# A change to a kernel

A Trainium2 kernel in Tile for eight cores. Each change is traced through the code before it is run; then its result is given, and at the end why.

## The inputs

From the reference program:

~~~python
D_MODEL = 1024
BATCH = 1
SEQ = 128
DEPTH = 1
DEC_BATCH = 1
DEC_SEQ = 1024
PAST_LEN = 128
GRID_W = 64
RWKV_WIDTH = D_MODEL // 2
HEAD_SIZE = 64
RWKV_HEADS = RWKV_WIDTH // HEAD_SIZE
CONV_WIDTH = D_MODEL - RWKV_WIDTH
CONV_GROUPS = 8
DECAY_LORA = 64
AAA_LORA = 64
GATE_LORA = 128
D_FF = 4 * D_MODEL
RWKV_SPLITS = (RWKV_WIDTH, RWKV_WIDTH, RWKV_WIDTH, DECAY_LORA, DECAY_LORA, AAA_LORA, AAA_LORA, GATE_LORA)
RWKV_OFFSETS = [int(o) for o in np.cumsum(RWKV_SPLITS)[:-1]]
RWKV_COLS = int(sum(RWKV_SPLITS))
IN_COLS = RWKV_COLS + 3 * CONV_WIDTH
NORM_EPS = 1e-6
GN_EPS = HEAD_SIZE * 1e-5
kernel_name = "hybrid_rwkv7_shortconv_diffusion_step"
_first_inputs = setup_float32
_narrow_inputs = setup_float32
~~~

## The kernel

This version passes the check below. Parts that the changes do not touch are left out, as marked.

~~~python
import math
import ml_dtypes
import numpy as np
import concourse.bass as bass
import concourse.tile as tile
from concourse import mybir
F32 = mybir.dt.float32
BF = mybir.dt.bfloat16
F16 = mybir.dt.float16
AL = mybir.AluOpType
AF = mybir.ActivationFunctionType
ALL = [list(range(8))]
ES = math.exp(-0.5)
X8 = ("core_a", "core_b", "hbm")
def input_shard_spec():
    spec = {}
    for n in ("w0_f", "w0_b", "a0_f", "a0_b", "k_k", "k_a", "ln_x_w", "ln_x_b"):
        spec[n] = (None, X8)
    for n in ("w_w2_f", "w_w2_b", "w_a2_f", "w_a2_b", "w_g2", "conv_w"):
# ... lines 20 to 24 left out
def _consts():
# ... lines 26 to 32 left out
    def add(name, a):
# ... lines 34 to 42 left out
    same = (p[:, None] // 64 == c[None, :] // 64).astype(np.float32)
    add("id", np.eye(128))
    add("i64", (q[:, None] == j[None, :]))
    add("mk0", np.concatenate([lt, le, lt, le, gt], 1))
    add("mk1", np.concatenate([gt, ge, gt, ge, lt], 1))
    pc, cc = p[:, None], c[None, :]
    add("t0", np.concatenate([same * (pc <= cc), same * (pc < cc), same * (pc > cc)], 1))
    add("t1", np.concatenate([same * (pc >= cc), same * (pc > cc), same * (pc < cc)], 1))
    add("cent", np.eye(128) - same / 64.0)
    add("blk", same / 64.0)
    return np.concatenate(cols, 1).astype(ml_dtypes.bfloat16), parts
def kernel(tc, ins, outs):
    nc = tc.nc
    V, S, P, T = nc.vector, nc.scalar, nc.gpsimd, nc.tensor
    pid = nc.partition_id()
    NT = 9
# ... lines 59 to 62 left out
    with es:
        P0 = es.enter_context(tc.tile_pool(name="p0", bufs=1))
        BIG = es.enter_context(tc.tile_pool(name="big", bufs=1))
        PSC = [contextlib.ExitStack()]
        PSP = [PSC[0].enter_context(tc.tile_pool(name="ps", bufs=8, space=bass.MemoryType.PSUM))]
        def bank(dt=F32, n=512):
            return PSP[0].tile([128, n], dt, name="bank", tag="bank")
        def psum_pool(name, bufs):
            PSC[0].close()
            PSC[0] = contextlib.ExitStack()
            PSP[0] = PSC[0].enter_context(tc.tile_pool(name=name, bufs=bufs, space=bass.MemoryType.PSUM))
        warmt = P0.tile([1, 8], F32, name="warmt")
        V.memset(warmt[:], 0.0)
        cs_raw = P0.tile([128, 2, 8], BF, name="cs_raw")
        nc.sync.dma_start(out=cs_raw[:, 0, :], in_=ins["c"][0, :].rearrange("(p j) -> p j", j=8))
        nc.scalar.dma_start(out=cs_raw[:, 1, :], in_=ins["c_ctx"][:].rearrange("(p j) -> p j", j=8))
        S.activation(warmt[:], warmt[:], AF.Tanh)
        x_sb = BIG.tile([128, NT, 1024], BF, name="x_sb", offset=0)
        hT = BIG.tile([128, 8, TOK], BF, name="hT", offset=18432)
        w_in = BIG.tile([128, 8, 480], BF, name="w_in", offset=36864)
# ... lines 83 to 88 stand in the diff
        ctab = nc.inline_tensor(cnp, name="ctab")
# ... lines 90 to 101 stand in the diff
        ident = cst("id")
        V.memset(w_in[:, :, 0:96], 0.0)
        NR = 35
        CKK, CKA, CRK, CLW, CLB, CML, CMR, CMV, CCV, CA0, CN2, CCG, CFG = 0, 1, 2, 3, 4, 5, 6, 7, 8, 11, 12, 20, 28
        NR = 36
# ... lines 107 to 135 stand in the diff
            lds(prm[rr:rr + 1, 0:64], ins[nm][0:1, :])
        lds(prm[CRK:CRK + 1, 0:64], ins["r_k"][0])
        lds(prm[CCV:CCV + 3, 64:128], ins["conv_w"][0])
        lds(prm[CN2:CN2 + 8, :], ins["norm2_g"][0].rearrange("(a b) -> a b", b=128))
        lds(prm[CCG:CCG + 8, 64:128], ins["conv_gain"][0].rearrange("(a b) -> a b", b=64))
        lds(prm[CFG:CFG + 8, :], ins["final_g"][:].rearrange("(a b) -> a b", b=128))
        lds(C[:, 192:CW], ctab[:, 192:CW])
        wg2 = P0.tile([128, 64], BF, name="wg2")
        lds(wg2[:], ins["w_g2"][0])
        s0r = P0.tile([64, 128], BF, name="s0r")
# ... lines 146 to 211 stand in the diff
                pb = bank()
                for k in range(nt):
# ... lines 214 to 220 stand in the diff
        pp = bank(BF, 1024)
        T.transpose(pp[:, 0:NR], prm[:], ident[0:NR, 0:NR])
        T.transpose(pp[64:128, 64:72], prm[0:8, 0:64], ident[0:8, 0:8])
        pc = P0.tile([128, NR], F32, name="pc")
        V.tensor_copy(pc[:, 5:NR], pp[:, 5:NR])
        V.tensor_copy(pc[0:64, 0:5], pp[0:64, 0:5])
        V.tensor_copy(pc[64:128, 0:5], pp[64:128, 64:69])
        def col(i):
            return pc[:, i:i + 1]
        omu = P0.tile([128, 3], F32, name="omu")
        hmu = P0.tile([128, 3], F32, name="hmu")
        V.tensor_scalar(omu[:], pc[:, CML:CML + 3], -1.0, 1.0, AL.mult, AL.add)
        V.tensor_scalar(hmu[:], pc[:, CML:CML + 3], 0.5, None, AL.mult)
        hka = P0.tile([128, 3], F32, name="hka")
        V.tensor_scalar(hka[:, 0:1], col(CKA), 0.5, None, AL.mult)
        V.tensor_scalar(hka[:, 1:2], col(CKA), -0.5, 1.0, AL.mult, AL.add)
        V.tensor_scalar(hka[:, 2:3], col(CA0), 0.5, None, AL.mult)
        A2c = contextlib.ExitStack()
        A2 = A2c.enter_context(tc.tile_pool(name="a2", bufs=1))
        def big(name, dt=BF, sh=None, tag=None):
            return A2.tile(sh or [128, TOK], dt, name=name, tag=tag or name)
        zh = [big("zh0", sh=[128, 1186]), big("zh1", sh=[128, 1186])]
        for z in zh:
            P.memset(z[:], 0.0)
        stmp = [big("stmp0"), big("stmp1")]
        def padv(z, np_):
            return (z[np_, 0:1056].rearrange("p (r c) -> p r c", c=66), z[np_, 1056:1186])
        def mixed(c0, M, mi, out, np_, zi, after):
# ... lines 249 to 251 left out
            for gi, (t0, n) in enumerate(GR):
# ... lines 253 to 256 left out
                if gi < 2:
                    g8 = slice(gi * 8, gi * 8 + 8)
                    S.activation(zs[:, g8, 1:65], pb[np_, :].rearrange("p (r c) -> p r c", c=64),
                                 AF.Copy, scale=hmu[np_, mi:mi + 1])
                    V.tensor_tensor(so[:, g8, :], zs[:, g8, 0:64], zs[:, g8, 2:66], AL.add)
                else:
                    S.activation(zp[:, 1:129], pb[np_, 0:128], AF.Copy, scale=hmu[np_, mi:mi + 1])
                    V.tensor_tensor(st[np_, 1024:1152], zp[:, 0:128], zp[:, 2:130], AL.add)
                V.scalar_tensor_tensor(out[np_, t0:t0 + n], pb[np_, 0:n], omu[np_, mi:mi + 1],
                                       st[np_, t0:t0 + n], AL.mult, AL.add)
                after(slice(t0, t0 + n), pb, n)
                yield
        zl = big("zl")
        for _ in mixed(0, 96, 0, zl, slice(0, 96), 0, lambda sl, pb, n: S.activation(zl[0:16, sl], zl[0:16, sl], AF.Tanh)):
            pass
        wl = big("wl", tag="a")
        al = big("al", tag="b")
        gl = big("gl")
        with tc.collective(replica_groups=ALL, shared_outs=[wl[:], al[:], gl[:]], sems=3) as cc:
            n0 = cc.remote_dma_broadcast_einops(wl[:], zl[0:16], remote_sem=cc.sems[0], repeat="R p f -> S (R p) f")
            n1 = cc.remote_dma_broadcast_einops(al[:], zl[32:48], remote_sem=cc.sems[1], repeat="R p f -> S (R p) f")
            S.activation(zl[64:80], zl[64:80], AF.Tanh, scale=0.5)
            V.tensor_scalar(zl[64:80], zl[64:80], 0.5, 0.5, AL.mult, AL.add)
            n2 = cc.remote_dma_broadcast_einops(gl[:], zl[64:80], remote_sem=cc.sems[2], repeat="R p f -> S (R p) f")
            cc.wait_inc(cc.sems[0], n0, acquire=[wl[:]])
            cc.wait_inc(cc.sems[1], n1, acquire=[al[:]])
            cc.wait_inc(cc.sems[2], n2, acquire=[gl[:]])
        rk = big("rk")
        kT = big("kT", tag="c")
# ... lines 286 to 305 stand in the diff
            V.tensor_copy(kT[0:64, sl], rk[64:128, sl])
            V.tensor_copy(kT[64:128, sl], rk[64:128, sl])
            V.tensor_scalar(kraw[:, sl], kT[:, sl], nkk[:], None, AL.mult)
            pk = bank()
            for k in range(nt):
                T.matmul(pk[:, k:k + 1], lhsT=sqk[64:128, k * 128:(k + 1) * 128], rhs=ones[64:128, 0:1], start=True, stop=True)
            V.tensor_scalar(nk[:, tl], pk[:, 0:nt], 1e-12, None, AL.add)
            P.tensor_tensor(nk[:, tl], nk[:, tl], mhalf[:, tl], AL.pow)
# ... lines 314 to 320 stand in the diff
            V.tensor_tensor(nkh[:, 1, tl], nk[:, tl], nkh[:, 0, tl], AL.subtract)
            pb = bank()
            for k in range(nt):
                for q in range(2):
                    T.matmul(pb[:, k * 128:(k + 1) * 128], lhsT=nkh[:, q, i0 + k:i0 + k + 1].to_broadcast([128, 128]), rhs=ident,
                             start=(q == 0), stop=(q == 1))
            V.tensor_tensor(kkT[:, sl], pb[:, 0:nt * 128], kraw[:, sl], AL.mult)
        sw = big("sw", F16, [128, 1186], tag="f")[:, 0:TOK].rearrange("p (i x) -> p i x", x=128)
        asg = big("asg", tag="d")
        kd = big("kd")
        kaT = big("kaT")
        KR = big("KR", BF, [128, TOK])
        DR = big("DR", BF, [128, 18, 3, 64])
        kt, be, ke, bee = big("kt"), big("be"), big("ke"), big("bee", tag="stmp1")
        late = {}
# ... lines 336 to 342 stand in the diff
            E1c = E1.rearrange("p (c t) -> p c t", t=64)
            sl = slice(i0 * 128, (i0 + nt) * 128)
            c0, c1 = 2 * i0, 2 * (i0 + nt)
            kka(gi)
            yield
            pb = bank()
            for k in range(nt):
                i = i0 + k
                T.matmul(pb[:, k * 128:(k + 1) * 128], lhsT=wl[:, i * 128:(i + 1) * 128], rhs=lw[:, 0, :], start=True, stop=False)
                T.matmul(pb[:, k * 128:(k + 1) * 128], lhsT=ones[0:1, 0:128], rhs=w0r[:], start=False, stop=True)
            S.activation(sw[:, i0:i0 + nt, :], pb[:, 0:n].rearrange("p (a b) -> p a b", b=128), AF.Tanh, scale=0.5)
            V.tensor_scalar(sw[:, i0:i0 + nt, :], sw[:, i0:i0 + nt, :], 0.5, 0.5, AL.mult, AL.add)
            pb = bank()
            T.matmul(pb[:, 0:n], lhsT=lw[:, 1, :], rhs=al[:, sl], start=True, stop=True)
            S.activation(asg[:, sl], pb[:, 0:n], AF.Tanh, bias=hka[:, 2:3], scale=0.5)
            V.tensor_scalar(kd[:, sl], asg[:, sl], hka[:, 0:1], hka[:, 1:2], AL.mult, AL.add)
            V.tensor_scalar(asg[:, sl], asg[:, sl], -0.5, -0.5, AL.mult, AL.add)
            V.tensor_tensor(kd[:, sl], kd[:, sl], kT[:, sl], AL.mult)
            yield
            kkb(gi)
            V.tensor_tensor(kaT[:, sl], kkT[:, sl], asg[:, sl], AL.mult)
            yield
            for kind in range(3):
                pb = bank()
                for k in range(nt):
                    for d in range(2):
                        tri = cst("t%d" % d)[:, kind * 128:(kind + 1) * 128]
                        T.matmul(pb[64 * d:64 * d + 64, k * 128:(k + 1) * 128], lhsT=sw[:, i0 + k, 64 * d:64 * d + 64],
                                 rhs=tri, start=True, stop=True)
                if kind == 0:
                    S.activation(E2, pb[:, 0:n], AF.Exp, scale=ES)
                    S.activation(E1, pb[:, 0:n], AF.Exp, scale=-ES)
# ... lines 375 to 377 left out
                elif kind == 1:
                    S.activation(E0, pb[:, 0:n], AF.Exp, scale=-ES)
                else:
                    S.activation(Ee, pb[:, 0:n], AF.Exp, scale=-ES)
                yield
            V.tensor_tensor(KR[:, sl], kkT[:, sl], E0, AL.mult)
            V.tensor_tensor(ke[:, sl], kd[:, sl], Ee, AL.mult)
            V.tensor_tensor(bee[:, sl], kaT[:, sl], Ee, AL.mult)
            for d in range(2):
                hs = slice(64 * d, 64 * d + 64)
                P.tensor_tensor(DR[hs, c0:c1, 0, :], cst("i64")[hs].unsqueeze(1).to_broadcast([64, c1 - c0, 64]),
                                E1c[hs, :, (63 if d == 0 else 0):(64 if d == 0 else 1)].to_broadcast([64, c1 - c0, 64]), AL.mult)
            if "pr" not in late:
                late["pr"] = big("pr", tag="stmp0")
# ... lines 392 to 409 stand in the diff
        rcv = P0.tile([128, 8, 144], BF, name="rcv")
        HP = [slice(0, 64), slice(64, 128)]
        wo = P0.tile([128, 8, 1024], BF, name="wo")
        xT = P0.tile([128, 8, 144], BF, name="xT")
        mod2 = P0.tile([128, 4, 8, 2], F32, name="mod2")
        mexp = P0.tile([128, 4, 8, 144], BF, name="mexp")
        G1 = P0.tile([128, 576], BF, name="G1")
        G2 = P0.tile([128, 576], BF, name="G2")
        def par(ap, i0, nb, h):
            return ap.rearrange("p (i h t) -> p i h t", h=2, t=64)[:, i0:i0 + nb, h, :]
        def side_mod():
            pm2 = bank()
            for b in range(4):
                for j in range(8):
                    T.matmul(pm2[:, 2 * b:2 * b + 2], lhsT=wm2[:, j, b * 128:(b + 1) * 128], rhs=cs[:, j, :], start=(j == 0), stop=(j == 7))
            row2 = P0.tile([128, 4, 2], F32, name="row2")
            V.tensor_tensor(row2[:], pm2[:, 0:8].rearrange("p (b v) -> p b v", v=2), g1c[:, 10:14].unsqueeze(2).to_broadcast([128, 4, 2]), AL.add)
            with tc.collective(replica_groups=ALL, shared_outs=[mod2[:]], sems=1) as cc:
                n = cc.remote_dma_broadcast_einops(mod2[:].rearrange("p q (u b) v -> p (q u) (b v)", b=4), row2[:].rearrange("p b v -> p (b v)"),
                                                   remote_sem=cc.sems[0], repeat="R p f -> S p R f")
                cc.wait_inc(cc.sems[0], n, acquire=[mod2[:]])
# ... lines 431 to 438 stand in the diff
            V.tensor_scalar(mod2[:, 2], mod2[:, 2], 1.0, None, AL.add)
            for v in range(2):
                V.tensor_tensor(mod2[:, 2, :, v], mod2[:, 2, :, v], pc[:, CN2:CN2 + 8], AL.mult)
            for q in range(4):
                P.tensor_copy(mexp[:, q, :, 0:128], mod2[:, q, :, 0:1].to_broadcast([128, 8, 128]))
                P.tensor_copy(mexp[:, q, :, 128:144], mod2[:, q, :, 1:2].to_broadcast([128, 8, 16]))
            for _ in range(6):
                yield
            for g in range(2):
                pb = bank(BF, 1024)
                for k in range(4):
                    m = g * 4 + k
                    T.transpose(pb[:, k * 144:k * 144 + 128], xo[:, 0, m * 128:(m + 1) * 128], ident)
                    T.transpose(pb[:, k * 144 + 128:k * 144 + 144], xo[0:16, 1, m * 128:(m + 1) * 128], ident[0:16, 0:16])
                S.copy(xT[:, g * 4:g * 4 + 4, :], pb[:, 0:576].rearrange("p (m t) -> p m t", t=144))
                yield
        def side_conv():
            hc = big("hc", tag="rT")
            u = big("u", BF, [128, 1186], tag="f")
            P.memset(u[:], 0.0)
            us, up = padv(u, slice(64, 128))
            for gi, (t0, n) in enumerate(GR):
# ... lines 461 to 464 left out
                if gi < 2:
                    V.tensor_tensor(us[:, gi * 8:gi * 8 + 8, 1:65], pb[64:128, :].rearrange("p (r c) -> p r c", c=64),
# ... lines 467 to 473 left out
            for gi, (t0, n) in enumerate(GR):
                pb = bank()
                for w in range(3):
                    rhs = us[:, gi * 8:gi * 8 + 8, w:w + 64] if gi < 2 else up[:, w:w + 128]
                    T.matmul(pb[64:128, 0:n], lhsT=dcv[64:128, w, :], rhs=rhs, start=(w == 0), stop=(w == 2))
                if gi < 2:
                    V.tensor_tensor(send[64:128, gi * 4:gi * 4 + 4, 0:128], pb[64:128, :].rearrange("p (r c) -> p r c", c=128),
# ... lines 481 to 485 left out
            with tc.collective(replica_groups=ALL, shared_outs=[rcv[64:128]], sems=1) as cc:
                n = cc.remote_dma_broadcast_einops(rcv[64:128], send[64:128], remote_sem=cc.sems[0], rearrange="R p S f -> S p R f")
                cc.wait_inc(cc.sems[0], n, acquire=[rcv[64:128]])
            for j in range(4):
                t = BIG.tile([128, 8, 1024], BF, name="w1_%d" % j, offset=4096 + 16384 * j)
                P.tensor_copy(t[64:128, 0:8:4, 0:1], send[64:128, 0:2, 143:144])
# ... lines 492 to 494 left out
            for (i0, nb) in ((8, 1), (0, 8)):
                o0, n = i0 * 64, nb * 64
# ... lines 497 to 499 left out
                for h in range(2):
                    T.matmul(pbn[HP[h], 0:n], lhsT=rkcb[:].to_broadcast([128, 64]), rhs=par(late['pr'][:], i0, nb, h), start=True, stop=True)
                    T.matmul(pgx[HP[h], 0:n], lhsT=wg2[:], rhs=par(gl[:], i0, nb, h), start=True, stop=True)
                    V.tensor_tensor(G2[HP[h], sl].rearrange("p (k t) -> p k t", t=64),
                                    pbn[HP[h], 0:n].rearrange("p (k t) -> p k t", t=64), par(vT[0:64, :], i0, nb, h), AL.mult)
                yield
                S.activation(G1[:, sl], pgx[:, 0:n], AF.Copy, scale=col(CLW))
                V.scalar_tensor_tensor(G2[:, sl], G2[:, sl], col(CLB), pgx[:, 0:n], AL.add, AL.mult)
                yield
            for _ in range(4):
# ... lines 510 to 512 left out
            S.activation(sq2[64:128], rcv[64:128], AF.Square)
            pb = bank()
            for r in range(8):
                T.matmul(pb[:, 0:144], lhsT=ones[64:128, 128:256], rhs=sq2[64:128, r, :], start=(r == 0), stop=(r == 7))
            yield
            rsq(cr[64:128], pb[64:128, 0:144], epsn[64:128, 0:1])
            yield
            for r in range(8):
                V.scalar_tensor_tensor(rcv[64:128, r], rcv[64:128, r], pc[64:128, CCG + r:CCG + r + 1], cr[64:128], AL.mult, AL.mult)
                yield
        MRN = big("MRN", BF, [128, 18, 3, 64])
        MKI = {0: (0, 0), 1: (0, 1), 2: (0, 2), 7: (1, 0), 6: (1, 1), 5: (1, 2), 8: (2, 0), 3: (2, 1), 4: (2, 2)}
        MKT = {}
        def mkv(i):
            a, b = MKI[i]
            if a not in MKT:
# ... lines 529 to 535 stand in the diff
        cent = cst("cent")[0:64, 0:64]
        ps1 = bank()
        ps2 = bank()
        for i in range(NT):
            T.matmul(ps1[:, i * 64:(i + 1) * 64] if i < 8 else ps2[:, 0:64], lhsT=vT[0:64, i * 128:(i + 1) * 128],
# ... lines 541 to 546 stand in the diff
        V.tensor_copy(Sh[64:128, 15, :], ps0[64:128, 0:64])
        V.memset(Sh[0:64, 16, :], 0.0)
        V.memset(Sh[64:128, 17, :], 0.0)
        psum_pool("psw", 6)
        YB = [PSP[0].tile([128, 512], F32, name="yb%d" % g, bufs=1) for g in range(2)]
        def warm(n):
            for _ in range(n if left[0] else 0):
                T.matmul(YB[0][:, 256:512], lhsT=DR[:, 0, 2, 0:1].to_broadcast([128, 128]), rhs=C[:, 0:256], start=False, stop=False)
        for yb in YB:
            T.matmul(yb[:], lhsT=DR[:, 0, 2, 0:1].to_broadcast([128, 128]), rhs=C[:, 0:512], start=True, stop=False)
        WPc = contextlib.ExitStack()
        WP = WPc.enter_context(tc.tile_pool(name="wp", bufs=8))
# ... lines 559 to 563 left out
        def step(d, c, cn):
# ... lines 565 to 568 left out
            V.tensor_tensor(o, pb[dp, 0:64], MRN[dp, c, 2, :], AL.add)
# ... lines 570 to 572 left out
        def unit(i):
            ts_ = slice(i * 128, (i + 1) * 128)
            pt = bank(BF, 1024)
            T.transpose(pt[:, 0:128], KR[:, ts_], ident)
            T.transpose(pt[:, 128:256], ke[:, ts_], ident)
            T.transpose(pt[:, 256:384], bee[:, ts_], ident)
            TM = WP.tile([128, 512], BF, name="TM", bufs=5)
# ... lines 580 to 596 left out
            V.tensor_tensor(SN[:, :, 2, :], mkv(i)[:, :, 0:64], cst("i64").unsqueeze(1).to_broadcast([128, 2, 64]), AL.add)
# ... lines 598 to 606 left out
            for rd in range(2, 7):
                px = bank()
                for d in range(2):
                    for hp in HP:
# ... lines 611 to 618 left out
                        T.matmul(px[hp, o0 + 128:o0 + 192], lhsT=ident[hp, hp], rhs=cur[hp, d, 2, :], start=False, stop=True)
# ... lines 620 to 641 left out
            Wt = WP.tile([128, 2, 64], BF, name="Wt", bufs=5)
            pwv = pw[:, 0:256].rearrange("p (d a x) -> p d a x", d=2, a=2)
            S.copy(Wt[:], pwv[:, :, 0, :])
            S.copy(UU[:, i], pwv[:, :, 1, :])
            yield
            for h in range(2):
                hp = HP[h]
                pr3 = bank()
                for d in range(2):
                    dp = HP[d]
                    W = Wt[hp, d, :]
                    U = UU[hp, i, d, :]
# ... lines 654 to 659 left out
                V.tensor_tensor(MRN[:, 2 * i + h, :, :], pr3[:, 0:192].rearrange("p (a x) -> p a x", a=3), DR[:, 2 * i + h, :, :], AL.add)
# ... lines 661 to 674 left out
        slot = {8: (2, 0)}
        for k, i in enumerate((2, 3, 4, 5)):
            slot[i] = (0, k)
        for k, i in enumerate((0, 1, 6, 7)):
# ... lines 679 to 682 left out
        YZ = [big("yz0", sh=[128, 1186], tag="zh0"), big("yz1", sh=[128, 1186], tag="zh1"), big("yz2", tag="b")]
        yloc = set()
        def ylocal(i):
            yloc.add(i)
            g, k = slot[i]
            for h in range(2):
                hp = HP[h]
                o = YB[g][hp, k * 64:k * 64 + 64]
                for d in range(2):
                    T.matmul(o, lhsT=VT[hp, i, :], rhs=mkv(i)[hp, d, 192:256], start=(d == 0 and g == 2), stop=False)
                    T.matmul(o, lhsT=UU[hp, i, d, :], rhs=mkv(i)[hp, d, 64:128], start=False, stop=False)
# ... lines 694 to 701 left out
        def ynorm(g):
# ... lines 703 to 708 left out
            src = YB[g]
            if g == 2:
                S.copy(rbx[:, 0:n], src[:, 0:n])
                yield
                src = bank()
                T.matmul(src[:, 0:n], lhsT=cst("cent"), rhs=rbx[:, 0:n], start=True, stop=True)
            parts = (((2, 4, 0),), ((0, 2, 0), (6, 2, 2)), ((8, 1, 0),))[g]
            S.activation(sqd[:, 0:n], src[:, 0:n], AF.Square)
            for (i0, m, k0) in parts:
                V.tensor_tensor(dg[:, k0 * 64:(k0 + m) * 64], src[:, k0 * 64:(k0 + m) * 64], G1[:, i0 * 64:(i0 + m) * 64], AL.mult)
# ... lines 719 to 723 left out
            with nc.allow_low_precision("the factors multiply bf16 values"):
                rsq(yr[:], pv[0:64, 0:2 * nb], epsn[0:64, 2:3])
            yield
            pv = bank()
            for k in range(nb):
                for h in range(2):
                    T.matmul(pv[HP[h], k * 64:k * 64 + 64], lhsT=yr[:, 2 * k + h:2 * k + h + 1].to_broadcast([64, 64]),
                             rhs=ident[0:64, 0:64], start=True, stop=True)
            V.tensor_tensor(dg[:, 0:n], dg[:, 0:n], pv[:, 0:n], AL.mult)
            for (i0, m, k0) in parts:
                sl = slice(i0 * 64, (i0 + m) * 64)
                dl = slice(k0 * 64, (k0 + m) * 64)
                for h in range(2):
                    hp = HP[h]
                    if i0 < 8:
                        V.tensor_tensor(send[0:64, i0:i0 + m, 64 * h:64 * h + 64], dg[hp, dl].rearrange("p (k t) -> p k t", t=64),
                                        G2[hp, sl].rearrange("p (k t) -> p k t", t=64), AL.add)
                    else:
                        V.tensor_tensor(send[0:64, 4 * h:4 * h + 4, 128:144], dg[hp, dl].rearrange("p (k t) -> p k t", t=16),
                                        G2[hp, sl].rearrange("p (k t) -> p k t", t=16), AL.add)
        PX = big("PX", BF, [128, 6, 192], tag="d")
        def prefix():
            for e in range(5):
                pb = bank()
                for d in range(2):
                    dp = HP[d]
                    c = 10 + e if d == 0 else 5 - e
                    src = e - 1 if d == 0 else 5 - e
                    if e == 0:
                        T.matmul(pb[dp, 64:128], lhsT=MRN[dp, c, 0, :], rhs=ident[dp, dp], start=True, stop=True)
                    else:
                        T.matmul(pb[dp, 0:128], lhsT=MRN[dp, c, 0, :], rhs=PX[dp, src, 0:128], start=True, stop=True)
                        T.matmul(pb[dp, 128:192], lhsT=PX[dp, src, 64:128], rhs=MRN[dp, c, 0, :], start=True, stop=True)
                for d in range(2):
# ... lines 758 to 764 left out
                    else:
                        V.tensor_tensor(PX[dp, dst, 0:64], pb[dp, 0:64], MRN[dp, c, 2, :], AL.add)
# ... lines 767 to 770 left out
        def chain():
            px = prefix()
            todo = [3, 4]
            while todo:
# ... lines 775 to 781 left out
                if not pfx[0] and all(c in done for c in (0, 2, 4, 10, 12, 14)):
                    next(px, None)
# ... lines 784 to 791 left out
            while not pfx[0]:
                next(px, None)
# ... lines 794 to 796 left out
                dp = HP[d]
                for e in range(5):
                    T.matmul(pbs[d][dp, e * 64:e * 64 + 64], lhsT=PX[dp, e, 128:192], rhs=Sh[dp, 10 if d == 0 else 5, :], start=True, stop=True)
            for d in range(2):
                dp = HP[d]
                o = 11 if d == 0 else 0
                V.tensor_tensor(Sh[dp, o:o + 5, :], pbs[d][dp, 0:320].rearrange("p (e x) -> p e x", x=64), PX[dp, 0:5, 0:64], AL.add)
            yfin(3)
# ... lines 805 to 813 stand in the diff
            for g in list(gens):
# ... lines 815 to 827 stand in the diff
        for sd in sides:
            for g in sd:
                print("late side", g)
                for _ in g:
                    next(ch, None)
        for _ in ch:
            adv(yn)
        while yn:
            adv(yn)
        pwu1 = bank()
        for _ in range(8):
            T.matmul(pwu1[:], lhsT=ident, rhs=C[:, 0:512], start=True, stop=True)
        pst = bank(BF, 1024)
        T.transpose(pst[0:64, 0:128], Sf[:], ident)
# ... lines 842 to 846 left out
        B = es.enter_context(tc.tile_pool(name="b", bufs=1))
        with tc.collective(replica_groups=ALL, shared_outs=[rcv[0:64]], sems=1) as cc:
            n = cc.remote_dma_broadcast_einops(rcv[0:64], send[0:64], remote_sem=cc.sems[0], rearrange="R p S f -> S p R f")
            cc.wait_inc(cc.sems[0], n, acquire=[rcv[0:64]])
        w2 = []
        w2v = ins["w_ff2"][0].rearrange("(k p) d -> p k d", p=128)
# ... lines 853 to 857 left out
        with tc.collective(replica_groups=ALL, shared_outs=[sall[:]], sems=1) as cc:
            n = cc.remote_dma_broadcast_einops(sall[:], srow[:], remote_sem=cc.sems[0], repeat="R p f -> S p R f")
            cc.wait_inc(cc.sems[0], n, acquire=[sall[:]])
# ... lines 861 to 866 left out
        def resid(dst, base, q, lhs_of, rhs_of, nk, after):
            for (m0, nm_) in MG:
# ... lines 869 to 873 left out
                tmp = B.tile([128, 3, 144], BF, name="tmp%d" % q, bufs=2, tag="tmpa")
                V.tensor_tensor(tmp[:, 0:nm_], pb[:, 0:nm_ * 144].rearrange("p (m t) -> p m t", t=144), mexp[:, q, ms], AL.mult)
                V.tensor_tensor(dst[:, ms], tmp[:, 0:nm_], base[:, ms], AL.add)
                S.activation(sq[:, ms], dst[:, ms], AF.Square)
                after(m0, nm_, ms)
        def rstd(nm):
            pb = bank()
            for m in range(8):
                T.matmul(pb[:, 0:1], lhsT=sq[:, m, 0:128], rhs=ones[:, 256:257], start=(m == 0), stop=(m == 7))
            for m in range(8):
                T.matmul(pb[0:16, 1:2], lhsT=sq[:, m, 128:144], rhs=ones[:, 256:257], start=(m == 0), stop=(m == 7))
            rr = B.tile([128, 2], F32, name="rr" + nm)
            rsq(rr[:, 0:1], pb[:, 0:1], epsn[:, 0:1])
            rsq(rr[0:16, 1:2], pb[0:16, 1:2], epsn[0:16, 0:1])
# ... lines 888 to 892 left out
        for m in range(8):
            T.matmul(pbr[:, 0:144], lhsT=ones[:, 256:384], rhs=sq[:, m, :], start=(m == 0), stop=(m == 7))
        rb = B.tile([128, 144], BF, name="rb")
        with nc.allow_low_precision("rstd as bf16"):
            rsq(rb[:], pbr[:, 0:144], epsn[:, 0:1])
        pwu2 = bank()
        for _ in range(8):
            T.matmul(pwu2[:], lhsT=ident, rhs=C[:, 0:512], start=True, stop=True)
        h2 = B.tile([128, 8, 144], BF, name="h2", tag="h2")
        for (m0, nm_) in ((0, 2), (2, 6)):
            ms = slice(m0, m0 + nm_)
            V.tensor_tensor(h2[:, ms], x2a[:, ms], rb[:].unsqueeze(1).to_broadcast([128, nm_, 144]), AL.mult)
            V.tensor_tensor(h2[:, ms], h2[:, ms], mexp[:, 1, ms], AL.add)
        f1 = B.tile([128, 32, 144], BF, name="f1")
        m = 0
        while m < 32:
# ... lines 909 to 916 left out
            rl = B.tile([128, 3, 144], BF, name="rl", bufs=2)
# ... lines 918 to 924 left out
        def after3(m0, nm_, ms):
            V.tensor_tensor(x3g[:, ms], x3[:, ms], pc[:, CFG + m0:CFG + m0 + nm_].unsqueeze(2).to_broadcast([128, nm_, 144]), AL.mult)
            for m in range(m0, m0 + nm_):
                T.transpose(ptk[:, m * 128:(m + 1) * 128], x3g[:, m, 0:128], ident)
                T.transpose(ptp[0:16, m * 128:(m + 1) * 128], x3g[:, m, 128:144], ident)
        resid(x3, x2, 3, lambda k, m: w2[m // 2][:, k, (m % 2) * 128:(m % 2) * 128 + 128], lambda k: f1[:, k, :], 32, after3)
        rr3 = rstd("3")
        ysb = BIG.tile([128, 1024], BF, name="ysb", offset=32768)
        yps = BIG.tile([16, 1024], BF, name="yps", offset=34816)
        V.tensor_scalar(ysb[:, 0:576], ptk[:, 0:576], rr3[:, 0:1], None, AL.mult)
        S.activation(ysb[:, 576:1024], ptk[:, 576:1024], AF.Copy, scale=rr3[:, 0:1])
        V.tensor_scalar(yps[:, 0:576], ptp[0:16, 0:576], rr3[0:16, 1:2], None, AL.mult)
        S.activation(yps[:, 576:1024], ptp[0:16, 576:1024], AF.Copy, scale=rr3[0:16, 1:2])
        yall = BIG.tile([128, 8, 1024], BF, name="yall", offset=0)
        ypall = BIG.tile([16, 8, 1024], BF, name="ypall", offset=16384)
        with tc.collective(replica_groups=ALL, shared_outs=[yall[:], ypall[:]], sems=2) as cc:
            n1 = cc.remote_dma_broadcast_einops(ypall[:], yps[:], remote_sem=cc.sems[1], repeat="R p f -> S p R f")
            n2 = cc.remote_dma_broadcast_einops(yall[:], ysb[:], remote_sem=cc.sems[0], repeat="R p f -> S p R f")
            cc.wait_inc(cc.sems[1], n1, acquire=[ypall[:]])
            cc.wait_inc(cc.sems[0], n2, acquire=[yall[:]])
# ... lines 945 to 949 left out
~~~

## The check

Each version is built for the chip and then run in the instruction-level simulator with its race detector on. The run must end, and the outputs must be finite and agree with the reference within bounds. A version can fail by a data race, a semaphore race, a deadlock, NaN or inf, wrong values, a read of memory that it has not written, or a refusal by the build. The simulator fills memory that was never written with NaN and refuses most reads of bytes that still belong to an earlier tile. Tile gives a tile its slot at its first write; tiles of one tag take their slots in the order in which the code first writes them, while other ready work may be reordered; a deadlock over slots is found when the kernel is built. The race detector takes semaphore waits and drains, with what follows from them, as order. Queue order serves between TensorE's matmuls and transposes, except in the row-tile case below; on another engine it does not order a compute instruction's write after an earlier compute instruction's read, whatever the distance. It also counts as data races, when nothing orders them, two engines on one PSUM bank and 32-partition quadrant, reads included; two matmuls from different row tiles of one tiling mode into one bank and quadrant; and two Pool instructions in which different Q7 cores both read or both write the same 16 partitions, the cores being counted from each operand's start partition. A wait on an engine's compute instruction covers its earlier compute instructions. Most reads of SBUF or PSUM bytes last written under another tensor's name are refused, padding included.

## Change 1, to the kernel above

~~~diff
--- before.py
+++ after.py
@@ -83,6 +83,8 @@
         wm1 = BIG.tile([128, 8, 256], BF, name="wm1", offset=44544)
         wm2 = BIG.tile([128, 8, 512], BF, name="wm2", offset=48640)
         wmv = ins["w_mod"][0].rearrange("(p j) n -> p j n", j=8)
+        xo = BIG.tile([128, 2, 1024], BF, name="xo", offset=59136)
+        nc.sync.dma_start(out=xo[:, 0, :], in_=ins["x_sample"][0, bass.ds(pid * 128, 128), :])
         nc.sync.dma_start(out=wm1[:], in_=wmv[:, :, bass.ds(pid * 256, 256)])
         cnp, cpos = _consts()
         CW = cnp.shape[1]
@@ -90,12 +92,12 @@
         C = P0.tile([128, CW], BF, name="C")
         nc.sync.dma_start(out=C[:, 0:192], in_=ctab[:, 0:192])
         prg = P0.tile([14, 128], BF, name="prg")
-        P.dma_start(out=prg[8:10], in_=ins["b_mod"][0, bass.ds(pid * 256, 256)].rearrange("(a b) -> a b", b=128))
-        P.dma_start(out=prg[0:8], in_=ins["norm1_g"][0].rearrange("(a b) -> a b", b=128))
-        P.dma_start(out=prg[10:14], in_=ins["b_mod"][0, bass.ds(pid * 512 + 2048, 512)].rearrange("(a b) -> a b", b=128))
-        for i in range(NT):
-            src = ins["x_sample"][0, i * 128:(i + 1) * 128, :] if i < 8 else ins["x_prompt"][0]
-            nc.sync.dma_start(out=x_sb[:, i, :], in_=src)
+        nc.scalar.dma_start(out=prg[8:10], in_=ins["b_mod"][0, bass.ds(pid * 256, 256)].rearrange("(a b) -> a b", b=128))
+        nc.scalar.dma_start(out=prg[0:8], in_=ins["norm1_g"][0].rearrange("(a b) -> a b", b=128))
+        nc.scalar.dma_start(out=prg[10:14], in_=ins["b_mod"][0, bass.ds(pid * 512 + 2048, 512)].rearrange("(a b) -> a b", b=128))
+        nc.sync.dma_start(out=x_sb[:, 8, :], in_=ins["x_prompt"][0])
+        for i in range(4):
+            nc.sync.dma_start(out=x_sb[:, i, :], in_=ins["x_sample"][0, i * 128:(i + 1) * 128, :])
         def cst(n):
             o, w = cpos[n]
             return C[:, o:o + w]
@@ -107,29 +109,67 @@
         prm = P0.tile([NR, 128], BF, name="prm")
         V.memset(prm[:], 0.0)
         mu = ins["mu_shift"]
-        def ldp(out, in_):
-            P.dma_start(out=out, in_=in_)
         def lds(out, in_):
             nc.sync.dma_start(out=out, in_=in_)
         w0r = P0.tile([1, 128], BF, name="w0r")
         lw = P0.tile([128, 2, 128], BF, name="lw")
         V.memset(lw[:], 0.0)
-        ldp(prm[CML:CML + 1, 0:96].rearrange("o (a b) -> o a b", b=32)[:, :, 0:16],
-            mu[0:1, 1536:1920].rearrange("o (a b) -> o a b", b=128)[:, :, bass.ds(pid * 16, 16)])
-        ldp(prm[CMR:CMR + 1, :].rearrange("o (a b) -> o a b", b=64),
-            mu[0:1, 0:1024].rearrange("o (a b) -> o a b", b=512)[:, :, bass.ds(pid * 64, 64)])
-        ldp(prm[CMV:CMV + 1, 0:64], mu[0:1, bass.ds(pid * 64 + 1024, 64)])
-        for q, (f, b) in enumerate((("w_w2_f", "w_w2_b"), ("w_a2_f", "w_a2_b"))):
-            ldp(lw[0:64, q, 0:64], ins[f][0])
-            ldp(lw[64:128, q, 64:128], ins[b][0])
-            if q == 0:
-                ldp(w0r[:, 0:64], ins["w0_f"][0:1, :])
-                ldp(w0r[:, 64:128], ins["w0_b"][0:1, :])
+        csg = P0.tile([128, 2, 8], F32, name="csg")
+        cs = P0.tile([128, 8, 2], BF, name="cs")
+        S.activation(csg[:], cs_raw[:], AF.Tanh, scale=0.5)
+        V.tensor_scalar(csg[:], csg[:], 0.5, 0.5, AL.mult, AL.add)
+        V.tensor_tensor(cs[:].rearrange("p j v -> p v j"), csg[:], cs_raw[:], AL.mult)
+        pm = bank()
+        for b in range(2):
+            for j in range(8):
+                T.matmul(pm[:, 2 * b:2 * b + 2], lhsT=wm1[:, j, b * 128:(b + 1) * 128], rhs=cs[:, j, :], start=(j == 0), stop=(j == 7))
+        pgb = bank(BF, 1024)
+        T.transpose(pgb[:, 0:14], prg[:], ident[0:14, 0:14])
+        g1c = P0.tile([128, 14], F32, name="g1c")
+        V.tensor_copy(g1c[:], pgb[:, 0:14])
+        epsn = P0.tile([128, 3], F32, name="epsn")
+        V.memset(epsn[:, 0:1], 1e-6)
+        V.memset(epsn[:, 1:2], 1e-12)
+        V.memset(epsn[:, 2:3], 64e-5)
+        mhalf = P0.tile([128, NT], F32, name="mhalf")
+        V.memset(mhalf[:], -0.5)
+        ones = P0.tile([128, 384], BF, name="ones")
+        V.memset(ones[:, 0:128], 1.0)
+        V.memset(ones[:, 128:256], 1.0 / 512)
+        V.memset(ones[:, 256:384], 1.0 / 1024)
+        row1 = P0.tile([128, 6], F32, name="row1")
+        all1 = P0.tile([128, 8, 6], F32, name="all1")
+        ss = P0.tile([128, 2], F32, name="ss")
+        with tc.tile_pool(name="junk", bufs=1) as JP:
+            jk = JP.tile([128, 2, 1024], BF, name="jk")
+            S.activation(jk[:, 0], xo[:, 0, :], AF.Square, accum_out=ss[:, 0:1])
+            V.scalar_tensor_tensor(jk[:, 1], x_sb[:, 8, :], 1.0, x_sb[:, 8, :], AL.mult, AL.mult, accum_out=ss[:, 1:2])
+        V.tensor_scalar(ss[:], ss[:], 1024e-6, None, AL.add)
+        P.tensor_tensor(row1[:, 4:6], ss[:], mhalf[:, 0:2], AL.pow)
+        V.tensor_tensor(row1[:, 0:4].rearrange("p (b v) -> p b v", v=2), pm[:, 0:4].rearrange("p (b v) -> p b v", v=2),
+                        g1c[:, 8:10].unsqueeze(2).to_broadcast([128, 2, 2]), AL.add)
+        with tc.collective(replica_groups=ALL, shared_outs=[all1[:]], sems=1) as cc:
+            n = cc.remote_dma_broadcast_einops(all1[:], row1[:], remote_sem=cc.sems[0], repeat="R p f -> S p R f")
+            cc.wait_inc(cc.sems[0], n, acquire=[all1[:]])
+        V.tensor_copy(x_sb[:, 4, 0:1], row1[:, 4:5])
+        for i in range(4, 8):
+            nc.sync.dma_start(out=x_sb[:, i, :], in_=ins["x_sample"][0, i * 128:(i + 1) * 128, :])
         wiv = ins["w_in"][0].rearrange("(m p) c -> p m c", p=128)
         for a in range(3):
             lds(w_in[:, :, 32 * a:32 * a + 16], wiv[:, :, bass.ds(pid * 16 + 1536 + 128 * a, 16)])
         for a, so in enumerate((0, 512, 1024, 1920, 2432, 2944)):
             lds(w_in[:, :, 96 + 64 * a:160 + 64 * a], wiv[:, :, bass.ds(pid * 64 + so, 64)])
+        lds(prm[CML:CML + 1, 0:96].rearrange("o (a b) -> o a b", b=32)[:, :, 0:16],
+            mu[0:1, 1536:1920].rearrange("o (a b) -> o a b", b=128)[:, :, bass.ds(pid * 16, 16)])
+        lds(prm[CMR:CMR + 1, :].rearrange("o (a b) -> o a b", b=64),
+            mu[0:1, 0:1024].rearrange("o (a b) -> o a b", b=512)[:, :, bass.ds(pid * 64, 64)])
+        lds(prm[CMV:CMV + 1, 0:64], mu[0:1, bass.ds(pid * 64 + 1024, 64)])
+        for q, (f, b) in enumerate((("w_w2_f", "w_w2_b"), ("w_a2_f", "w_a2_b"))):
+            lds(lw[0:64, q, 0:64], ins[f][0])
+            lds(lw[64:128, q, 64:128], ins[b][0])
+            if q == 0:
+                lds(w0r[:, 0:64], ins["w0_f"][0:1, :])
+                lds(w0r[:, 64:128], ins["w0_b"][0:1, :])
         lds(prm[CA0:CA0 + 1, 0:64], ins["a0_f"][0:1, :])
         lds(prm[CA0:CA0 + 1, 64:128], ins["a0_b"][0:1, :])
         for rr, nm in ((CKK, "k_k"), (CKA, "k_a"), (CLW, "ln_x_w"), (CLB, "ln_x_b")):
@@ -146,66 +186,26 @@
         lds(s0r[:, 0:64], ins["state_rwkv_fwd"][0, 0, 0])
         lds(s0r[:, 64:128], ins["state_rwkv_bwd"][0, 0, 0])
         lds(wm2[:], wmv[:, :, bass.ds(pid * 512 + 2048, 512)])
-        csg = P0.tile([128, 2, 8], F32, name="csg")
-        cs = P0.tile([128, 8, 2], BF, name="cs")
-        S.activation(csg[:], cs_raw[:], AF.Tanh, scale=0.5)
-        V.tensor_scalar(csg[:], csg[:], 0.5, 0.5, AL.mult, AL.add)
-        V.tensor_tensor(cs[:].rearrange("p j v -> p v j"), csg[:], cs_raw[:], AL.mult)
-        pm = bank()
-        for b in range(2):
-            for j in range(8):
-                T.matmul(pm[:, 2 * b:2 * b + 2], lhsT=wm1[:, j, b * 128:(b + 1) * 128], rhs=cs[:, j, :], start=(j == 0), stop=(j == 7))
-        pgb = bank(BF, 1024)
-        T.transpose(pgb[:, 0:14], prg[:], ident[0:14, 0:14])
-        g1c = P0.tile([128, 14], F32, name="g1c")
-        V.tensor_copy(g1c[:], pgb[:, 0:14])
-        row1 = P0.tile([128, 2, 2], F32, name="row1")
-        V.tensor_tensor(row1[:], pm[:, 0:4].rearrange("p (b v) -> p b v", v=2), g1c[:, 8:10].unsqueeze(2).to_broadcast([128, 2, 2]), AL.add)
-        all1 = P0.tile([128, 8, 2, 2], F32, name="all1")
-        with tc.collective(replica_groups=ALL, shared_outs=[all1[:]], sems=1) as cc:
-            n = cc.remote_dma_broadcast_einops(all1[:].rearrange("p r b v -> p r (b v)"), row1[:].rearrange("p b v -> p (b v)"),
-                                               remote_sem=cc.sems[0], repeat="R p f -> S p R f")
-            cc.wait_inc(cc.sems[0], n, acquire=[all1[:]])
-        epsn = P0.tile([128, 3], F32, name="epsn")
-        V.memset(epsn[:, 0:1], 1e-6)
-        V.memset(epsn[:, 1:2], 1e-12)
-        V.memset(epsn[:, 2:3], 64e-5)
         def rsq(out, in_, eps):
             tl = P0.tile([128, 144], F32, name="sqv", bufs=1)
             ps = out.start_partition()
             t = tl[ps:ps + in_.shape[0], 0:in_.shape[1]]
             S.activation(t, in_, AF.Sqrt, bias=eps)
             V.reciprocal(out, t)
-        mhalf = P0.tile([128, NT], F32, name="mhalf")
-        V.memset(mhalf[:], -0.5)
-        ones = P0.tile([128, 384], BF, name="ones")
-        V.memset(ones[:, 0:128], 1.0)
-        V.memset(ones[:, 128:256], 1.0 / 512)
-        V.memset(ones[:, 256:384], 1.0 / 1024)
-        ss = P0.tile([128, NT], F32, name="ss")
-        rs = P0.tile([128, NT], F32, name="rs")
         dg_ = BIG.tile([128, NT, 128], BF, name="dg_", offset=56832)
-        with tc.tile_pool(name="junk", bufs=2) as JP:
-            for (a, b) in ((0, 4), (4, 8), (8, 9)):
-                for i in range(a, b):
-                    jk = JP.tile([128, 1024], BF, name="jk%d" % (i % 2))
-                    if i % 2 == 0:
-                        S.activation(jk[:], x_sb[:, i, :], AF.Square, accum_out=ss[:, i:i + 1])
-                    else:
-                        V.scalar_tensor_tensor(jk[:], x_sb[:, i, :], 1.0, x_sb[:, i, :], AL.mult, AL.mult, accum_out=ss[:, i:i + 1])
-                V.tensor_scalar(rs[:, a:b], ss[:, a:b], 1024e-6, None, AL.add)
-                P.tensor_tensor(rs[:, a:b], rs[:, a:b], mhalf[:, a:b], AL.pow)
-                for i in range(a, b):
-                    V.tensor_scalar(dg_[:, i, :], ident, rs[:, i:i + 1], 32.0, AL.mult, AL.mult)
-                if a == 0:
-                    pwu = bank()
-                    for i in range(3, 7):
-                        for k in range(2):
-                            T.matmul(pwu[:], lhsT=ident, rhs=x_sb[:, i, 512 * k:512 * k + 512], start=True, stop=True)
-        sh1 = all1[:, 0:4].rearrange("p r b v -> p (r b) v")
+        pwu = bank()
+        for i in range(1, 5):
+            for k in range(3):
+                T.matmul(pwu[:], lhsT=ident, rhs=x_sb[:, i, 256 * k:256 * k + 512], start=True, stop=True)
+        sh1 = P0.tile([128, 8, 2], F32, name="sh1")
         gs1 = P0.tile([128, 8, 2], F32, name="gs1")
-        V.scalar_tensor_tensor(gs1[:], all1[:, 4:8].rearrange("p r b v -> p (r b) v"), 1.0,
-                               g1c[:, 0:8].unsqueeze(2).to_broadcast([128, 8, 2]), AL.add, AL.mult)
+        for i in range(4):
+            V.tensor_scalar(dg_[:, i, :], ident, all1[:, i, 4:5], 32.0, AL.mult, AL.mult)
+        V.tensor_copy(sh1[:].rearrange("p (r b) v -> p r (b v)", b=2), all1[:, 0:4, 0:4])
+        V.tensor_scalar(gs1[:].rearrange("p (r b) v -> p r (b v)", b=2), all1[:, 4:8, 0:4], 1.0, None, AL.add)
+        V.tensor_tensor(gs1[:], gs1[:], g1c[:, 0:8].unsqueeze(2).to_broadcast([128, 8, 2]), AL.mult)
+        for i in range(4, 9):
+            V.tensor_scalar(dg_[:, i, :], ident, all1[:, i, 4:5] if i < 8 else row1[:, 5:6], 32.0, AL.mult, AL.mult)
         tg = [(0, 4), (4, 4), (8, 1)]
         for gi, (t0, nt) in enumerate(tg):
             for m in range(8):
@@ -214,7 +214,7 @@
                     T.matmul(pb[:, k * 128:(k + 1) * 128], lhsT=x_sb[:, t0 + k, m * 128:(m + 1) * 128], rhs=dg_[:, t0 + k, :], start=True, stop=True)
                 v = 1 if gi == 2 else 0
                 o = hT[:, m, t0 * 128:(t0 + nt) * 128]
-                if m % 2 == 0 or m % 5 == 0:
+                if m % 2 == 0:
                     V.tensor_scalar(o, pb[:, 0:nt * 128], gs1[:, m, v:v + 1], sh1[:, m, v:v + 1], AL.mult, AL.add)
                 else:
                     S.activation(o, pb[:, 0:nt * 128], AF.Identity, bias=sh1[:, m, v:v + 1], scale=gs1[:, m, v:v + 1])
@@ -286,20 +286,21 @@
         rT = big("rT")
         vT = big("vT")
         gb = big("gb")
-        sqk = big("sqk", sh=[128, 512])
+        sqk = BIG.tile([128, 512], BF, name="sqk", offset=63232)
         nkk = P0.tile([128, 1], F32, name="nkk")
         V.tensor_scalar(nkk[:], col(CKK), -1.0, None, AL.mult)
         rkcb = P0.tile([128, 1], BF, name="rkcb")
         V.tensor_copy(rkcb[:], col(CRK))
         for _ in mixed(96, 128, 1, rk, slice(0, 128), 1, lambda sl, pb, n: None):
             pass
-        kraw = big("kraw", tag="zl")
+        kraw = big("kraw")
         kkT = kraw
         zv = mixed(224, 128, 2, vT, slice(0, 64), 0, lambda sl, pb, n: S.copy(gb[64:128, sl], pb[64:128, 0:n]))
         nk = P0.tile([128, NT], F32, name="nk")
         nkh = P0.tile([128, 2, NT], BF, name="nkh")
+        rg = [(0, 2), (6, 2), (2, 4), (8, 1)]
         def kka(gi):
-            i0, nt = tg[gi]
+            i0, nt = rg[gi]
             sl = slice(i0 * 128, (i0 + nt) * 128)
             tl = slice(i0, i0 + nt)
             S.activation(sqk[64:128, 0:nt * 128], rk[64:128, sl], AF.Square, scale=col(CKK)[64:128])
@@ -314,7 +315,7 @@
             P.tensor_copy(rT[0:64, sl], rk[0:64, sl])
             P.tensor_copy(rT[64:128, sl], rk[0:64, sl])
         def kkb(gi):
-            i0, nt = tg[gi]
+            i0, nt = rg[gi]
             sl = slice(i0 * 128, (i0 + nt) * 128)
             tl = slice(i0, i0 + nt)
             V.tensor_copy(nkh[:, 0, tl], nk[:, tl])
@@ -336,7 +337,7 @@
         P.memset(DR[:, :, 2, :], 0.0)
         grp_done = set()
         def grp(gi):
-            i0, nt = tg[gi]
+            i0, nt = rg[gi]
             n = nt * 128
             EX = big("EX%d" % gi, BF, [128, 4, n], tag="mk%d" % gi)
             E1, E0, E2, Ee = EX[:, 0, :], EX[:, 1, :], EX[:, 2, :], EX[:, 3, :]
@@ -392,18 +393,15 @@
             P.tensor_tensor(late["pr"][:, sl], kd[:, sl], rT[:, sl], AL.mult)
             grp_done.add(gi)
         g0 = grp(0)
+        next(zv)
+        next(g0)
+        next(g0)
         next(g0)
         next(zv)
-        next(g0)
-        next(zv)
-        next(g0)
         for _ in zv:
             pass
         for _ in g0:
             pass
-        pwu3 = bank()
-        for _ in range(6):
-            T.matmul(pwu3[:], lhsT=ident, rhs=C[:, 0:512], start=True, stop=True)
         w1 = []
         w1v = ins["w_ff1"][0].rearrange("(k p) f -> p k f", p=128)
         send = P0.tile([128, 8, 144], BF, name="send")
@@ -431,8 +429,6 @@
             yield
             for h in range(2):
                 nc.sync.dma_start(out=wo[64 * h:64 * h + 64], in_=ins["w_out"][0, 512 * h:512 * h + 512, :].rearrange("(r p) d -> p r d", p=64))
-            xo = BIG.tile([128, 2, 1024], BF, name="xo", offset=0)
-            nc.sync.dma_start(out=xo[:, 0, :], in_=ins["x_sample"][0, bass.ds(pid * 128, 128), :])
             nc.sync.dma_start(out=xo[0:16, 1, :], in_=ins["x_prompt"][0, bass.ds(pid * 16, 16), :])
             for _ in range(6):
                 yield
@@ -529,7 +525,7 @@
                 tl = big("MK%d" % a, BF, [128, 4, 512], tag="mk%d" % a) if a < 2 else big("MK2", BF, [128, 4, 512])
                 MKT[a] = tl[:].rearrange("p a x -> p (a x)")[:, 0:1920].rearrange("p (i d x) -> p i d x", i=3, d=2)
             return MKT[a][:, b]
-        UU = big("UU", BF, [128, NT, 2, 64], tag="a")
+        UU = big("UU", BF, [128, NT, 2, 64], tag="zl")
         VT = big("VT", BF, [128, NT, 64])
         Sh = big("Sh", BF, [128, 18, 64], tag="e")
         Sf = P0.tile([128, 64], BF, name="Sf")
@@ -541,6 +537,9 @@
                      rhs=cent if i < 8 else ident[0:64, 0:64], start=True, stop=True)
         S.copy(VT[:, 0:8], ps1[:].rearrange("p (i x) -> p i x", x=64))
         S.copy(VT[:, 8], ps2[:, 0:64])
+        pwu3 = bank()
+        for _ in range(8):
+            T.matmul(pwu3[:], lhsT=ident, rhs=C[:, 0:512], start=True, stop=True)
         ps0 = bank()
         T.matmul(ps0[:, 0:64], lhsT=s0r[:], rhs=cent, start=True, stop=True)
         V.tensor_copy(Sh[0:64, 0, :], ps0[0:64, 0:64])
@@ -805,9 +804,10 @@
             yfin(4)
             for i in (2, 5, 1, 6, 0, 7):
                 yfin(i)
+        grp_of = {i: g for g, (i0, nt) in enumerate(rg) for i in range(i0, i0 + nt)}
         queue = [0, 1, 7, 6, 2, 5, 8, 3, 4]
         live = []
-        sides = [[grp(1), grp(2), side_conv()], [side_mod()]]
+        sides = [[grp(1), grp(2), grp(3), side_conv()], [side_mod()]]
         ch = chain()
         tick = 0
         def adv(gens):
@@ -815,13 +815,13 @@
                 if next(g, 1) == 1:
                     gens.remove(g)
         while queue or live:
-            if queue and len(live) < 4 and tick % 3 == 0 and (queue[0] < 4 or (1 if queue[0] < 8 else 2) in grp_done):
+            if queue and len(live) < 4 and tick % 3 == 0 and grp_of[queue[0]] in grp_done:
                 live.append(unit(queue.pop(0)))
             tick += 1
             adv(live)
             next(ch, None)
             adv(yn)
-            warm(3)
+            warm(4)
             for sd in sides:
                 if sd and next(sd[0], 1) == 1:
                     sd.pop(0)
~~~

### Trace

1. Hunks in order.
 - xo moves to BIG offset 59136 and its row block loads early on SP.
 - The prg loads move from Pool to the ACT queue. x_sb loads become tile 8, then 0..3.
 - The conditioning matmuls, constants, ss and row1/all1 move up. Squares are taken of one token block per core plus the prompt. row1 is [128,6] and all1 [128,8,6]. x_sb 4..7 load after a one-column copy. The ldp loads become lds.
 - dg_ scales come from all1 and row1; sh1 becomes a tile; pwu is re-indexed.
 - The hT engine split changes.
 - sqk moves to BIG 63232, kraw gets its own tag, and rg replaces tg with four groups.
 - The g0/zv interleave changes, pwu3 moves, and side_mod loses xo's allocation.
 - UU takes tag "zl". grp_of, sides and warm(4) change.

2. BIG map in bytes. x_sb is 0..18432, hT ends at 36864, w_in at 44544, wm1 at 48640, wm2 at 56832. dg_ is 9*128*2 = 2304, ending at 59136. xo is 4096, ending at 63232, and sqk is 1024, ending at 64256. No early overlap exists among these. w1_3 spans 4096+49152 = 53248 to 69632, so it covers xo and sqk, whereas the old xo at 0..4096 lay under no w1 tile. Are the last uses of xo and sqk before that write?

3. side_mod has one yield after its collective, six, six more, then one per transpose group. The second group runs on its 15th `next`. sides[0] runs one `next` per tick. A grp has yields after kka, after kd, after kaT and three for kinds, so it ends on the 7th. Groups 1, 2, 3 end on ticks 7, 14, 21, and side_conv starts on tick 22. xo's last transpose is on tick 15, and kka(3), the last sqk user, is also on tick 15. `P.tensor_copy(t[64:128, 0:8:4, 0:1], ...)` comes later in program order, so w1_3 waits for releases that lie behind it, with no cycle.

4. Normalisation. row1[:,4] is (ss0 + 1024e-6)^-0.5 for tokens pid*128+p, and the factor 32 in dg_ makes it rsqrt(mean+1e-6). all1[:, i, 4:5] on partition p is therefore token i*128+p, for i = 0, a middle 3, and 7. Tile 8 uses `row1[:, 5:6]`, computed locally from the whole prompt. All six row1 columns are written (V 0:4, Pool 4:6) before the broadcast reads them. The values agree.

5. Shift and gain. sh1 viewed `p r (b v)` receives all1[:, 0:4, 0:4]; d = r*256+b*128+p gives m = 2r+b, matching `sh1[:, m, v:v+1]`. gs1 is all1[:, 4:8] plus 1, times g1c[:, 0:8]. Same formula as before.

6. `V.tensor_copy(x_sb[:, 4, 0:1], row1[:, 4:5])` puts a value into x_sb, and the later DMA of tile 4 overwrites it. The dependency is write after write on one tile, which the framework tracks. No read lies between. pwu reads tiles 1..4 over columns 256k..256k+512, k=2 giving 512..1024; in bounds and after tile 4's load. Its bank is never read.

7. DMA engines. The Trainium skill's DMA page makes casting DMAs SWDGE only. Do the moved loads cast? norm2_g, a0_f, w_g2 and w_mod already went through SP into BF tiles, so same-typed inputs are indicated; the types of mu_shift, w_w2_f and b_mod are not printed. Their stores into prm and lw follow the V memsets on the same tiles, tracked as tile dependencies. The ACT queue uses pid offsets for the first time in the printed lines; nothing shown forbids that.

8. Operands. The Pool pow reads ss and mhalf in SBUF. jk halves are written by ACT and V, disjoint. pm is read by V only, from PSUM as one tensor input. epsn, ones and mhalf are each written before their first reader. `rsq` is still defined before its uses.

9. Groups. rg covers 0,1 / 6,7 / 2..5 / 8, every tile once. kka slices sqk locally from 0, at most 512 columns, and nk by absolute tile. The pb widths are 256, 256, 512, 128. Every bank in a grp step is consumed in that step. The interleave change is harmless: grp reads no vT in the printed lines, and pr (tag stmp0) is first written after zv has run out.

10. Tags. wl (tag "a") is read by grp(1..3) while units run, but UU now uses "zl", whose last reader is the n2 broadcast, so UU can start. kraw no longer shares that tag. EX0 on mk0 ends before unit(0) writes MK0. EX1 on mk1 ends with grp(1), and unit 7, the first MK1 writer, is gated by `grp_of[queue[0]] in grp_done`. EX2 and EX3 have tags of their own. EX0 is 2048 bytes and MK0 4096; a tag's slot takes the largest of its tiles, so the smaller first tile is admissible.

11. PX (tag "d", after asg) needs chunks of units 2 and 5, which start at or after tick indices 15 and 18 and have at least five rounds plus more yields; grp(3) ends at index 20. u (tag f, after sw) and hc (tag rT) follow grp(3) in the same list. yz2 (tag b, after al) comes with ynorm, later still. No reversal.

12. Does a later side_conv leave G1/G2 unwritten when ynorm reads them? side_conv now starts at tick 22 rather than 15, but unit 8 also waits for grp(3), and the prompt block is written first in `((8, 1), (0, 8))`. ynorm(2) needs unit 8 complete and its chain steps. The other ynorms need yfin after prefix, hence units 3 and 4, the last started. The yields in lines 461 to 473 and 661 to 701 are left out; the visible order favours G1 first.

13. warm(4) adds products with the zeroed DR[:,0,2], so YB is unaffected. pwu3 writes one unread bank of the old pool. Space: A2 gains 3072+1024 for mk2/mk3 and 2304 for kraw, and loses 1024 for sqk, so 5376 net; P0 hardly changes and BIG's end stays at 69632. The total cannot be formed because WP tiles are left out.

14. Weighing. No printed line gives a certain fault. The remaining doubts are 5376 bytes of growth, the unequal sizes on tag mk0, and the timing of G1 against ynorm(2). The riskiest new access is xo under w1_3, closed by the position of side_conv behind `grp(1), grp(2), grp(3)` in `sides`. The forecast is a pass, with a space refusal the likeliest alternative.

Verdict before the run: it passes the check (chance of passing: 66 in 100).

### Result

The version passed the check.

## Why change 1 passed

A near version deadlocked:

~~~text
concourse.bass_interp.DeadlockException: Deadlock detected!
Tile u_1809 (needed by I-1810, InstMemset from kernel.py::454) is waiting for a slot of tag 'f' of pool 'a2' (bufs=1); all of that tag's slots are held by sw_510.
Tile UU_632 (needed by I-1075, InstTensorCopy from kernel.py::644) is waiting for a slot of tag 'a' of pool 'a2' (bufs=1); all of that tag's slots are held by wl_448.
If the tiles on a line above must be live at the same time, raise bufs= for their tag or give some of them another tag.
Core 0, ins I-1118, InstMatmult from kernel.py::658 deadlocked waiting for instruction I-1075, InstTensorCopy from kernel.py::644 to complete in instruction I-1118
[cut]
~~~

From that version to this one:

~~~diff
--- before.py
+++ after.py
@@ -526,5 +526,5 @@
                 MKT[a] = tl[:].rearrange("p a x -> p (a x)")[:, 0:1920].rearrange("p (i d x) -> p i d x", i=3, d=2)
             return MKT[a][:, b]
-        UU = big("UU", BF, [128, NT, 2, 64], tag="a")
+        UU = big("UU", BF, [128, NT, 2, 64], tag="zl")
         VT = big("VT", BF, [128, NT, 64])
         Sh = big("Sh", BF, [128, 18, 64], tag="e")
~~~

The place most likely to break is the slot that `UU` inherits. `wl` owns tag "a", and `grp` reads it in `lhsT=wl[:, i * 128:(i + 1) * 128]` on its second step. With `sides = [[grp(1), grp(2), grp(3), side_conv()], ...]`, one step a tick and seven a group, `grp(3)` makes the last read on tick 16. The message shows that a unit's `S.copy(UU[:, i], ...)` comes before that; the yields that place it are partly left out.

The near version kept `tag="a"`, and the message names the pair: `UU_632` waits for the slot "held by wl_448". I-1118, a TensorE matmul, waits for the UU copy I-1075. The `wl` matmuls that would free the slot likely stand behind I-1118 on TensorE. The line about `u_1809` and `sw_510` likely follows, since `grp(3)` also reads `sw`, up to its sixth step.

`tag="zl"` breaks the cycle: the last reader of `zl` is the n2 broadcast, before any unit, and `kraw = big("kraw")` no longer takes that slot. Both tiles are 2304 bytes.

The earlier kernel had tag "a" too, but its last `wl` read was in `grp(2)`, tick 9, likely ahead of the first UU write. The deciding rule is that a tag's one slot passes to the next tile only after every access to the earlier one. The message shows the slot held with `bufs=1`, and the check's text says that a tile takes its slot at its first write.

On a chip. No chip run of this version is shown, and a pass in the simulator leaves that open.

The trace in hindsight. The forecast was right. Step 10 decided it: it saw `wl` being read by `grp(1..3)` while units run and closed that with the "zl" tag, and noted that `kraw` had left it. Step 14 nevertheless named `xo` under `w1_3` as the riskiest access. Step 12 leaned on left-out yields ("the visible order favours G1 first"), and step 7 on input types not printed. The pass settles the doubts about space, the unequal tiles on mk0, and G1 against `ynorm(2)`, for the build and simulator only.

To carry over. When work is split into more groups that run interleaved with other generators, find the new last reader of every tile whose one slot (`bufs=1`) a later tile of its tag reuses, and check that it is issued before that later tile's first write.
